# A change to a kernel

A Trainium2 kernel in raw Bass. Each change is traced through the code before it is run; then its result is given, and at the end why.

## The inputs

From the reference program:

~~~python
D_MODEL = 1024
BATCH = 1
SEQ = 512
DEPTH = 1
MEM_TOKENS = 256
N_MEM_HEADS = 4
DH_MEM = 128
MEM_WIDTH = N_MEM_HEADS * DH_MEM
N_DIFF_HEADS = 8
DH_DIFF = 64
DIFF_Q_WIDTH = N_DIFF_HEADS * 2 * DH_DIFF
DIFF_V_WIDTH = N_DIFF_HEADS * 2 * DH_DIFF
Q_BLOCK = 128
POOL_WINDOWS = (2, 4, 8, 16)
POOL_GROUPS = len(POOL_WINDOWS)
POOL_GROUP_WIDTH = 128
POOL_WIDTH = POOL_GROUPS * POOL_GROUP_WIDTH
N_BRANCHES = 3
IN_COLS = 2 * DIFF_Q_WIDTH + DIFF_V_WIDTH + POOL_WIDTH + MEM_WIDTH + N_BRANCHES * D_MODEL
D_FF = 2816
CONV_WIDTH = 3
NORM_EPS = 1e-6
DEPTH_2 = 2
GRID_W = 64
CTX_LEN = 256
HEAD_DIM = 64
ROPE_THETA = 10000.0
EPS = 1e-6
NEG_INF = -1e30
ATTN_SCALE = HEAD_DIM ** -0.5
A_HEADS = 8
A_KV_HEADS = 2
B_HEADS = 8
B_KV_HEADS = 2
B_WINDOW = 128
C_WIDTH = 512
C_CONV = 31
D_HEADS = 8
NA_KH = 8
NA_KW = 16
A_Q = A_HEADS * HEAD_DIM
A_KV = A_KV_HEADS * HEAD_DIM
B_Q = B_HEADS * HEAD_DIM
B_KV = B_KV_HEADS * HEAD_DIM
D_W = D_HEADS * HEAD_DIM
EVEN_IN = sum(EVEN_WIDTHS)
def setup_inputs(seed=0):
    out = dict(first_inputs(seed))
    for name, value in second_inputs(seed + 1).items():
        if name != "x":
            out[name + "_2"] = value
    return out
def setup_inputs(seed=0):
    import zlib
    import numpy as np
    out = dict(_drawn_inputs(seed))
    spreads = {}
    factors = {'lambda_k1': 3.181,
     'lambda_q2': 3.335,
     'norm_mem': 8.0,
     'conv_b': 3.311,
     'ctx_2': 5.928,
     'mod_b_2': 8.0,
     'norm_g_2': 8.0,
     'a_q_gain_2': 8.0,
     'a_k_gain_2': 8.0,
     'b_sink_2': 8.0,
     'c_dw_b_2': 42.828,
     'c_ln_g_2': 22.424,
     'c_ln_b_2': 57.481,
     'd_rpb_2': 8.0}
    for name, (base, spread) in spreads.items():
        noise = np.random.default_rng([zlib.crc32(name.encode()), seed]).standard_normal(out[name].shape)
        drawn = base * np.exp(spread * noise) if base else spread * noise
        out[name] = __import__('jax').numpy.asarray(drawn.astype(out[name].dtype))
    for name, factor in factors.items():
        out[name] = (out[name] * factor).astype(out[name].dtype)
    return out
~~~

## The kernel

This version passes the check below. Parts that the changes do not touch are left out, as marked.

~~~python
import math
from contextlib import contextmanager
import numpy as np
import concourse.bass as bass
from concourse import mybir
from concourse.alu_op_type import AluOpType as ALU
F32 = mybir.dt.float32
F32R = mybir.dt.float32r
ACT = mybir.ActivationFunctionType
AX = mybir.AxisListType.X
P = 128
EPS = 1e-6
D_MODEL, SEQ, MEM, CTX = 1024, 512, 256, 256
DT = D_MODEL // P
NB = SEQ // P
CB = CTX // P
ALL = CTX + SEQ
DIFF_HEADS, DIFF_DH = 8, 64
MEM_HEADS = 4
# ... lines 20 to 22 left out
D_FF, FT = 2816, 2816 // P
# ... lines 24 to 26 left out
CT = 512 // P
MASKED = -1e30
LARGE = 3e38
MOD_COLS = 256
# ... lines 31 to 36 left out
    at, places = 0, {}
    for name, n in ROWS.items():
        places[name] = at
# ... lines 40 to 76 left out
    q_col, k_col, _, used = near_columns()
# ... lines 78 to 96 left out
        self.at = {e: n + 1 for n, e in enumerate(self.events)}
# ... lines 98 to 101 left out
    def by(self, *event):
        event = event if len(event) > 1 else event[0]
        assert self.n < len(self.events) and self.events[self.n] == event, (self.name, event, self.events[self.n:self.n + 2])
        self.n += 1
        return self.sem, 1
ONE = lambda n: [1] * n
GATED_POOL = [1, 1, 2] * 4
JOBS = [("up_", ONE(4)), ("q", ONE(8)), ("k", ONE(8)), ("v", [0, 4] * 4), ("pg", GATED_POOL), ("qm", ONE(4)), ("km", ONE(4)),
        ("vm", [0, 2] * 2), ("agt", ONE(16)), ("mg", GATED_POOL), ("wo", ONE(8)), ("up", ONE(44)), ("dn", ONE(24)),
        ("qA", ONE(4)), ("kA", ONE(1)), ("vA", ONE(1)), ("kB", ONE(1)), ("qB", ONE(4)),
        ("vB", ONE(1)), ("ag", ONE(4)), ("bg", ONE(4)), ("wo2", ONE(8)),
        ("u0", ONE(4)), ("u1", ONE(4)), ("dq", ONE(4)), ("dk", ONE(4)), ("dv", [0, 6] * 2), ("dg", ONE(4)), ("cg", ONE(4)),
        ("wo3", ONE(8))]
# ... lines 115 to 123 stand in the diff
    return [(name, i) for i in range(start, n)]
def taken(table):
    return [(job, u) for job, pattern in table.items() for u, c in enumerate(pattern) if c != "-"]
def build(nc, a):
    PE, ACTE, DVE, POOL, SP = nc.tensor, nc.scalar, nc.vector, nc.gpsimd, nc.sync
    base = [(nc.sbuf_base + 63) // 64 * 64]
    def sb(name, shape, dt=F32):
        size = 4 * int(np.prod(shape[1:]))
        at = base[0]
        base[0] += (size + 63) // 64 * 64
        return nc.alloc_sbuf_tensor_at(name, shape, dt, offset=at)
# ... lines 135 to 137 left out
    xT = sb("x_T", [P, DT, SEQ])
    hhi, hlo = sb("h_hi", [P, DT, SEQ], F32R), sb("h_lo", [P, DT, SEQ], F32R)
    C0 = base[0]
    chi, clo = sb("c_hi", [P, DT, CTX], F32R), sb("c_lo", [P, DT, CTX], F32R)
    places, n_groups = row_places()
    cols = sb("cols", [P, n_groups * P])
# ... lines 144 to 150 stand in the diff
    modT = sb("mod_T", [P, 2, 24, 2])
    R0 = base[0]
    R_END = nc.sbuf_usable_end
    def region(at):
        pos = [at]
        def put(name, shape, dt=F32):
            size = 4 * int(np.prod(shape[1:]))
            t = nc.alloc_sbuf_tensor_at(name, shape, dt, offset=pos[0])
            pos[0] += (size + 63) // 64 * 64
            put.end = pos[0]
            assert put.end <= R_END, (name, put.end, R_END)
            return t
        return put
    ps = nc.alloc_psum_tensor("ps", [P, 8 * 512], F32)
    def bank(b, n=512, off=0, parts=P):
        return ps[0:parts, b * 512 + off:b * 512 + off + n]
# ... lines 167 to 169 left out
    def f(ap):
        return ap.bitcast(F32)
    eps = small[:, 0:1]
# ... lines 173 to 178 left out
    zero1 = small[:, 20:21]
    slopes = small[:, 24:32]
    sm = small[:, 48:80]
    hs, hrms = small[:, 96:128], small[:, 128:160]
    gsc = small[:, 160:192].rearrange("p (n t) -> p n t", n=4)
# ... lines 184 to 187 left out
    put = region(R0)
# ... lines 189 to 196 left out
    put = region(R0 + 16384)
    ahi, alo = put("a_hi", [P, DT, SEQ], F32R), put("a_lo", [P, DT, SEQ], F32R)
    yT = region(R0)("y_T", [P, DT, SEQ])
    put = region(F0)
    mhi, mlo = put("m_hi", [P, DT, MEM], F32R), put("m_lo", [P, DT, MEM], F32R)
    xin2 = region(F0)("x_again", [P, NB, D_MODEL])
    put = region(G0)
# ... lines 204 to 208 left out
    put = region(G0)
# ... lines 210 to 212 left out
    put = region(G0)
    kmT = put("km_T", [P, MEM_HEADS, MEM])
    vm = put("vm", [P, CB, MEM_HEADS * P])
    mod_sums = [[region(H0)("mod_sums0", [P, 2, MOD_COLS]), region(F0)("mod_sums0_odd", [P, 2, MOD_COLS])],
                [nc.alloc_sbuf_tensor_at("mod_sums1", [P, 2, MOD_COLS], F32, offset=C0 - 2048),
                 region(R0 + 90112)("mod_sums1_odd", [P, 2, MOD_COLS])]]
    min_ = region(H0 + 2048)("mem_in", [P, CB, D_MODEL])
    om = region(H0 + 2048)("om", [P, NB, MEM_HEADS * P])
    put = region(C0)
    xjunk = [put(f"x_squares{n}", [P, D_MODEL]) for n in range(4)]
    mod_raw = [nc.alloc_sbuf_tensor_at(f"mod_raw{p}", [P, DT * MOD_COLS], F32, offset=C0 + p * 8192) for p in range(2)]
    put = region(C0)
    sc2 = [put(f"diff_s{n}", [P, 2, SEQ]) for n in range(3)]
    aT = [put(f"diff_aT{n}", [P, SEQ]) for n in range(2)]
    put = region(C0)
# ... lines 228 to 231 left out
    put = region(R0)
    fhi, flo = put("f_hi", [P, FT, SEQ], F32R), put("f_lo", [P, FT, SEQ], F32R)
    put = region(C0)
    cbuf = [put(f"conv{n}", [P, SEQ]) for n in range(4)]
    gel = [put(f"gel{n}", [P, SEQ]) for n in range(2)]
    up_scale = put("up_scale", [P, SEQ])
# ... lines 238 to 243 stand in the diff
    kk_ = {x_: put(f"k_{x_}", [P, ALL]) for x_ in "AB"}
    kx_ = {x_: put(f"k_crossed_{x_}", [P, ALL]) for x_ in "AB"}
    v3 = {x_: put(f"v_{x_}", [P, ALL // P, P]) for x_ in "AB"}
    WORK2 = put.end
# ... lines 248 to 250 left out
    put = region(WORK2)
# ... lines 252 to 261 left out
    put = region(GATED_AT)
# ... lines 263 to 267 left out
    put = region(O0)
# ... lines 269 to 276 left out
    put = region(C0)
# ... lines 278 to 280 left out
    put = region(oend)
# ... lines 282 to 284 left out
    put = region(R0)
    dbias += [put(f"bias{n}", [P, W2]) for n in range(2, 4)]
    assert put.end <= O0
    put = region(O0 + 4 * CT * (SEQ + 2 * PADC + 2 + SEQ + SEQ))
    ohi, olo = put("o_hi", [P, DT, SEQ], F32R), put("o_lo", [P, DT, SEQ], F32R)
    put = region(C0)
    sg = [put(f"sg{n}", [P, SEQ]) for n in range(2)]
    pg = [put(f"pg{n}", [P, SEQ]) for n in range(2)]
# ... lines 293 to 299 stand in the diff
        wdiag[n] = put(f"diag_{n}", [P, width])
        wsq[n] = [put(f"square_{n}{i}", [P, width]) for i in range(2)]
# ... lines 302 to 304 left out
    for n, at in SUM_AT.items():
        put = region(at)
# ... lines 307 to 313 stand in the diff
    signals = []
    def signal(name, events):
        signals.append(Signal(nc, name, events))
        return signals[-1]
    first_chunk, n_chunks, chunk_last, round_after, n_tiles = {}, 0, [], {}, {}
    for job, ends in JOBS:
        first_chunk[job], u = n_chunks, 0
# ... lines 321 to 342 left out
    ctx_landed = nc.alloc_semaphore("ctx_landed")
# ... lines 344 to 353 left out
    chunk_lo = signal("chunk_lo", range(n_chunks))
    tile_done = signal("tile_done", [e for job, _ in JOBS for e in each(job, n_tiles[job])])
    freed_act = signal("freed_act", taken(BY_ACT))
    freed_dve = signal("freed_dve", taken(BY_DVE))
# ... lines 358 to 364 left out
    fm_turned = signal("fm_turned", each("c", DT))
    fm_act = signal("fm_act", each("c", DT))
    lam_summed = signal("lam_summed", ["sum", "row", "cols"])
    lam_exp = signal("lam_exp", [0])
    lam_spread = signal("lam_spread", [0])
# ... lines 370 to 390 stand in the diff
    maxed = signal("maxed", units)
# ... lines 392 to 423 left out
    product = signal("product", mods)
    mod_set = signal("mod_set", mods)
# ... lines 426 to 446 left out
    ffn_lo = signal("ffn_lo", range(FT))
# ... lines 448 to 483 left out
    def in_ring(name, tiles, emptied, banks=(0, 1, 2, 3)):
        for u in range(tiles):
            b = banks[u % len(banks)]
            BANK[name, u], BEFORE[name, u] = b, holder.get(b)
            EMPTIED[name, u] = emptied(u)
            holder[b] = (name, u)
# ... lines 490 to 502 left out
    in_ring("om", 4, lambda u: [ts_lo("om", u)], (2, 3))
    in_ring("mg", 16, by_table("mg"), TWO)
    in_ring("wo", 8, by_table("wo"))
# ... lines 506 to 512 stand in the diff
    in_ring("kB", 1, lambda u: [kv_taken("B", 0)], (0,))
    in_ring("qB", 4, by_table("qB"), (1, 0))
    in_ring("vB", 1, lambda u: [kv_taken("B", 1)], (6,))
    in_ring("wo2", 8, by_table("wo2"), (0, 1, 2))
    for name, n in (("u0", 4), ("u1", 4), ("dq", 4), ("dk", 4), ("dv", 12), ("cg", 4), ("wo3", 8)):
        in_ring(name, n, by_table(name), dict(dk=TWO, dv=(1, 3), cg=(1, 2, 3, 0)).get(name, (0, 1, 2, 3)))
    def ring_bank(name, u):
        return BANK[name, u]
    def wait_bank(name, u):
        if BEFORE[name, u]:
            for s in EMPTIED[BEFORE[name, u]]:
                PE.wait_ge(*s)
    def act_step(ins):
        ins.then_inc(act_chain, 1)
        chained["act"] += 1
    def act_after():
        ACTE.wait_ge(act_chain, chained["act"])
    def dve_step(ins):
        ins.then_inc(dve_chain, 1)
        chained["dve"] += 1
# ... lines 533 to 539 stand in the diff
    w_in, ev, od = a["w_in"][0], a["ev_w_in_2"][0], a["od_w_in_2"][0]
    D = D_MODEL
    def at_cols(w, start, end, width=P, r0=0, r1=D_MODEL):
        return [(w[r0:r1, c:c + width], (r1 - r0) // P, width) for c in range(start, end, width)]
    FF = D_FF
    SOURCES = dict(
        qm=at_cols(w_in, 3584, 4096), up_=at_cols(w_in, 3072, 3584), km=at_cols(a["w_mem_kv"][0], 0, 512),
        vm=at_cols(a["w_mem_kv"][0], 512, 1024), q=at_cols(w_in, 0, 1024), k=at_cols(w_in, 1024, 2048),
        v=at_cols(w_in, 2048, 3072), wo=at_cols(a["w_out"][0], 0, 1024),
        agt=[c for j in range(0, 1024, 256)
             for c in at_cols(w_in, 4096 + j, 4352 + j) + at_cols(a["w_attn_branch"][0], j, j + 256)],
        mg=[c for j in range(0, 1024, 256)
            for c in at_cols(w_in, 6144 + j, 6400 + j) + at_cols(a["w_mem_branch"][0], j, j + 256, 256, 0, 512)],
        pg=[c for j in range(0, 1024, 256)
            for c in at_cols(w_in, 5120 + j, 5376 + j) + at_cols(a["w_pool_branch"][0], j, j + 256, 256, 0, 512)],
        up=[c for i in range(FF // 256) for h in (0, FF) for c in at_cols(a["w_up"][0], h + 256 * i, h + 256 * i + 256)],
        dn=[c for t in range(8) for k in range(3)
            for c in at_cols(a["w_down"][0], P * t, P * t + P, P, 8 * k * P, min(8 * k + 8, FT) * P)],
        qA=at_cols(ev, 0, 512), qB=at_cols(ev, 1280, 1792), kA=at_cols(ev, 512, 640), vA=at_cols(ev, 640, 768), kB=at_cols(ev, 1792, 1920), vB=at_cols(ev, 1920, 2048),
        ag=at_cols(ev, 768, 1280), bg=at_cols(ev, 2048, 2560), wo2=at_cols(a["ev_w_out_2"][0], 0, 1024),
        u0=at_cols(od, 0, 256) + at_cols(od, 512, 768), u1=at_cols(od, 256, 512) + at_cols(od, 768, 1024),
        dq=at_cols(od, 1536, 2048), dk=at_cols(od, 2048, 2560), dv=at_cols(od, 2560, 3072), dg=at_cols(od, 3072, 3584),
        cg=at_cols(od, 1024, 1536), wo3=at_cols(a["od_w_out_2"][0], 0, 1024))
    CHUNKS = [c for job, _ in JOBS for c in SOURCES[job]]
    assert len(CHUNKS) == n_chunks
    def sp_chunk(c):
        src, kt, n = CHUNKS[c]
# ... lines 567 to 579 left out
        src = a["mod_w_2"][layer][:, m * MOD_COLS:(m + 1) * MOD_COLS]
        SP.dma_start(mod_raw[m % 2][:].rearrange("p (k n) -> p k n", k=DT),
                     src.rearrange("(k p) n -> p k n", p=P)).then_inc(mod_landed[m % 2], 16)
    def act_round(c):
        if c >= n_chunks:
            return
        p, n = c % PLACES, CHUNKS[c][1] * CHUNKS[c][2]
        ACTE.wait_ge(chunk_landed[p], 16 * (c // PLACES + 1))
        if c >= PLACES:
            ACTE.wait_ge(*tile_done(*chunk_last[c - PLACES]))
        ACTE.activation(whi[:, p, 0:n], raw[:, p, 0:n], ACT.Copy).then_inc(*chunk_hi.by(c))
    def pool_windows():
# ... lines 592 to 601 left out
        for g, w in enumerate(POOL_WINDOWS):
# ... lines 603 to 615 left out
            POOL.wait_ge(pool_step, steps[0])
            POOL.tensor_tensor(upT[:, g, POOL_PAD:], cur[:, POOL_PAD:], upT[:, g, POOL_PAD:],
                               ALU.subtract).then_inc(*windows.by(g))
            POOL.wait_ge(*windows(g))
            yield
    def pool_squares():
        total = wdiag["h2"][:]
        for t in range(1, DT):
            POOL.wait_ge(*squared("h2", t))
# ... lines 625 to 635 stand in the diff
            if c >= first_chunk["q"] + 4:
                next(means, None)
# ... lines 638 to 641 left out
    def chunk_views(c):
        _, kt, n = CHUNKS[c]
        return [t[:, c % PLACES, 0:kt * n].rearrange("p (k n) -> p k n", k=kt) for t in (whi, wlo)]
# ... lines 645 to 647 left out
    def mm3(out, whi_, wlo_, xhi_, xlo_, first, last, flip=False):
        for n, (w, x) in enumerate(((wlo_, xhi_), (whi_, xlo_), (whi_, xhi_))):
            l, r = (x, w) if flip else (w, x)
            ins = PE.matmul(out, l, r, start=first and n == 0, stop=last and n == 2)
        return ins
    def pe_idle(n, operand, b):
        for _ in range(n):
            PE.matmul(bank(b), operand[:, 0:P], operand[:, 0:SEQ])
    def pe_tile(job, u, xs, hi, lo, kt, ready=None, order=None):
        b = ring_bank(job, u)
        wait_bank(job, u)
        for n, (xh, xl, tok_) in enumerate(xs):
# ... lines 660 to 670 left out
    def pe_gemm(job, xs, ready=None, after_tile=None, first=0, order=None):
# ... lines 672 to 719 left out
    def dve_take(job, evict, long=lambda u: False):
        for u in range(n_tiles[job]):
            if long(u):
                yield
            evict(u)
            yield
# ... lines 726 to 738 left out
    def act_copy(job, u, dst, src, scale=1.0):
        ACTE.wait_ge(*tile_done(job, u))
        ACTE.activation(dst, src, ACT.Copy, scale=scale).then_inc(*freed_act.by(job, u))
    def dve_copy(job, u, dst, src, scale=None):
# ... lines 743 to 747 left out
    def run(steps):
        for _ in steps:
            pass
    X = [(hhi, hlo, SEQ)]
    M = [(mhi, mlo, MEM)]
    C = [(chi, clo, CTX)]
    XC = X + C
    TOKENS = dict(vm=[(mhi, mlo, b) for b in range(CB)], v=[(hhi, hlo, b) for b in range(NB)],
                  dv=[(chi, clo, b) for b in range(CB)] + [(hhi, hlo, b) for b in range(NB)])
    T_COPIED = dict(qm=(qmT, SEQ, 0, P ** -0.5), up_=(upT, SEQ, POOL_PAD, None), km=(kmT, MEM, 0, None))
    def act_copied(job):
        dst, n, at, scale = T_COPIED[job]
# ... lines 760 to 764 left out
        dst, n, at, scale = T_COPIED[job]
# ... lines 766 to 769 left out
    def act_tokens(job, dst, every=False):
# ... lines 771 to 775 left out
    def dve_tokens(job, dst):
        def evict(u):
            p, n = divmod(u, len(TOKENS[job]))
# ... lines 779 to 794 stand in the diff
            wait_bank(name, t)
            for k in range(NB):
                ins = PE.transpose(bank(ring_bank(name, t), P, k * P), block(t, k), ident[:])
            ins.then_inc(*ts_turned.by(name, t))
    def act_token_to_split(name, hi, n, gain=None):
        for t in range(n):
            ACTE.wait_ge(*ts_turned(name, t))
            if gain is None:
                ACTE.activation(hi[:, t, :], bank(ring_bank(name, t)), ACT.Copy).then_inc(*ts_hi.by(name, t))
            else:
                ACTE.activation(hi[:, t, :], bank(ring_bank(name, t)), ACT.Identity, scale=gain,
                                bias=zero1).then_inc(*ts_hi.by(name, t))
    def dve_token_to_split(name, hi, lo, n, gain=None):
        for t in range(n):
            DVE.wait_ge(*ts_hi(name, t))
            if gain is None:
                DVE.tensor_tensor(lo[:, t, :], bank(ring_bank(name, t)), f(hi[:, t, :]),
                                  ALU.subtract).then_inc(*ts_lo.by(name, t))
            else:
                DVE.scalar_tensor_tensor(lo[:, t, :], bank(ring_bank(name, t)), gain, f(hi[:, t, :]),
                                         ALU.mult, ALU.subtract).then_inc(*ts_lo.by(name, t))
    def act_squares(name, src, ready):
        for t in range(DT):
            ready(t)
# ... lines 819 to 826 stand in the diff
                                start=t == 0 and b == 0, stop=t == DT - 1, skip_group_check=True)
            ins.then_inc(*sqsum.by(name, t))
    def act_squares_summed(name, src):
        ACTE.activation(wdiag[name][:], src[:, 0, :], ACT.Square).then_inc(*squared.by(name, 0))
        for t in range(1, DT):
            if t >= 3:
                ACTE.wait_ge(*summed(name, t - 2))
            ACTE.activation(wsq[name][t % 2][:], src[:, t, :], ACT.Square).then_inc(*squared.by(name, t))
    def dve_squares_summed(name):
        for t in range(1, DT):
            DVE.wait_ge(*squared(name, t))
            if t >= 2:
                DVE.wait_ge(*summed(name, t - 1))
            DVE.tensor_tensor(wdiag[name][:], wdiag[name][:], wsq[name][t % 2][:],
                              ALU.add).then_inc(*summed.by(name, t))
    def sum_bank(name):
        return 4 if name == "c1" else 7
    def pe_sum_of_sum(name, sum_, last):
        PE.wait_ge(*last)
        nb = tokens(name) // P
        for b in range(nb):
            ins = PE.matmul(bank(sum_bank(name), 1, b), sum_[:, b * P:(b + 1) * P], ones[:, 0:1], start=b == 0, stop=True,
                            skip_group_check=True)
        ins.then_inc(*sqsum.by(name, DT - 1))
    def act_rms(name, preload=True, then=ACT.Exp):
        nb = tokens(name) // P
        if preload:
            ACTE.preload_act_table(ACT.Sqrt)
        ACTE.wait_ge(*sqsum(name, DT - 1))
        ACTE.activation(statistics(name)[0][:, 0:nb], bank(sum_bank(name), nb), ACT.Sqrt, scale=1.0 / D_MODEL,
                        bias=eps).then_inc(*rms.by(name))
        if then:
            ACTE.preload_act_table(then)
    def dve_rstd(name):
        nb = tokens(name) // P
        DVE.wait_ge(*rms(name))
        DVE.reciprocal(statistics(name)[1][:, 0:nb], statistics(name)[0][:, 0:nb]).then_inc(*rstd.by(name))
    def dve_diag(name):
        nb = tokens(name) // P
        DVE.wait_ge(*rstd(name))
        for b in range(nb):
            ins = DVE.scalar_tensor_tensor(wdiag[name][:, b * P:(b + 1) * P], ident[:], statistics(name)[1][:, b:b + 1],
                                           ones[:], ALU.mult, ALU.mult)
        ins.then_inc(*diag.by(name))
    def pe_spread(name, b):
        PE.wait_ge(*diag(name))
        PE.matmul(bank(b, tokens(name)), ones[:], wdiag[name][:]).then_inc(*spread.by(name))
    def strips(ap):
        return ap.rearrange("p (c r) -> p c r", r=8)
    def grid(ap):
# ... lines 877 to 886 stand in the diff
            else:
                ACTE.activation(to(hi[:, t, 0:n]), of(wtmp[name][t % 3][:]), ACT.Identity,
                                bias=shift_of(t)).then_inc(*n_hi.by(name, t))
    def dve_apply(name, src, hi, lo, b, gain_of, shift_of=None):
# ... lines 891 to 983 left out
        rms_, _ = statistics(name)
# ... lines 985 to 990 left out
        rms_, rstd_ = statistics(name)
# ... lines 992 to 1067 left out
        DVE.tensor_scalar(nsink, bank(4, 8, 1), -1.0, None, ALU.mult).then_inc(*lam_summed.by("cols"))
    def pe_first_projections():
        pe_x()
        up_ = pe_gemm("up_", X, ready=lambda n, k: PE.wait_ge(*n_lo("h", k)))
        for _ in range(4):
# ... lines 1073 to 1086 left out
        up_ = act_copied("up_")
        for _ in range(4):
# ... lines 1089 to 1097 left out
        up_ = dve_copied("up_")
        for _ in range(4):
# ... lines 1100 to 1111 left out
    def pe_attention(x_, us, probs, probsT, before=lambda s: None):
# ... lines 1113 to 1153 left out
    def dve_attention(x_, us, probsT, scale=1.0, before=lambda s: None):
# ... lines 1155 to 1202 left out
    def act_attention(x_, us, probs, probsT, scale=1.0, before=lambda s: None):
# ... lines 1204 to 1234 left out
    def dve_weigh(layer, m):
        DVE.wait_ge(mod_landed[m % 2], 16 * (layer * MOD_CHUNKS // 2 + m // 2 + 1))
        if m >= len(mod_sums[layer]):
            DVE.wait_ge(*product(layer, m - len(mod_sums[layer])))
        w = mod_raw[m % 2][:].rearrange("p (k n) -> p k n", k=DT)
        at = chained["dve"]
        for k in range(DT):
            for n in range(2):
                out, c = mod_sum(layer, m)[:, n, :], cond[:, k, n:n + 1]
                if k == 0:
                    dve_step(DVE.scalar_tensor_tensor(out, w[:, k, :], c, zero1.to_broadcast([P, MOD_COLS]), ALU.mult, ALU.add))
                else:
                    DVE.wait_ge(dve_chain, at + 2 * k + n - 1)
                    ins = DVE.scalar_tensor_tensor(out, w[:, k, :], c, out, ALU.mult, ALU.add)
                    if (k, n) == (DT - 1, 1):
                        ins.then_inc(*weighed.by(layer, m))
                    else:
                        dve_step(ins)
    def mod_bank(layer, m):
        return (7, 3)[m % 2] if layer == 1 and m >= MOD_LATE else 4 + m % 2
    def pe_product(layer, m):
        PE.wait_ge(*weighed(layer, m))
        if m >= 2:
            PE.wait_ge(*mod_set(layer, m - 2))
        for o in range(2):
            for n in range(2):
                ins = PE.matmul(bank(mod_bank(layer, m), 1, 2 * o + n), mod_sum(layer, m)[:, n, o * P:(o + 1) * P], ones[:, 0:1])
        ins.then_inc(*product.by(layer, m))
    def dve_mod_set(layer, m):
        DVE.wait_ge(*product(layer, m))
        for o in range(2):
            t = layer * 3 * DT + 2 * m + o
            ins = DVE.tensor_scalar(mod_flat[:, t, :], bank(mod_bank(layer, m), 2, 2 * o), col("mod_b_2", t), None, ALU.add)
        ins.then_inc(*mod_set.by(layer, m))
# ... lines 1269 to 1366 left out
    def act_gated_branch(job, after=lambda u: None, before_branch=lambda: None):
# ... lines 1368 to 1381 left out
    def dve_gated_branch(job, after=lambda u: None, before_branch=lambda: None):
# ... lines 1383 to 1429 left out
        ACTE.wait_ge(*tile_done("pg", 15))
# ... lines 1431 to 1439 left out
            DVE.tensor_scalar(mdiag[:, b, :], ident[:], statistics("mem")[1][:, b:b + 1], None,
                              ALU.mult).then_inc(*diag.by("mem", b))
        for t in range(DT):
            DVE.wait_ge(*n_hi("mem", t))
            DVE.scalar_tensor_tensor(mlo[:, t, :], bank(ring_bank("mem", t), MEM), col("norm_mem", t), f(mhi[:, t, :]),
                                     ALU.mult, ALU.subtract).then_inc(*n_lo.by("mem", t))
# ... lines 1446 to 1491 left out
        at = pe_gated_branch("agt", [(ahi, alo, SEQ)], DT, lambda: pe_token_to_split(
            "ao", lambda t, k: qT[:, t, k * P:(k + 1) * P], DT, lambda t: head_scaled(t)),
            lambda n, k: PE.wait_ge(*ts_lo("ao", k)))
        for _ in range(5):
# ... lines 1496 to 1502 left out
        ACTE.activation(hrms, hs, ACT.Sqrt, scale=1.0 / P, bias=eps).then_inc(*head_rms.by(0))
# ... lines 1504 to 1604 left out
    UP_FIRST = 3
    def pe_up_first():
        views = [chunk_views(first_chunk["up"] + u) for u in range(UP_FIRST)]
        for k in range(DT):
            if k + 3 < DT:
                pe_x_back(k + 3)
            PE.wait_ge(*n_lo("h2", k))
            for u, (hi, lo) in enumerate(views):
                if k == 0:
                    PE.wait_ge(*chunk_lo(first_chunk["up"] + u))
                    wait_bank("up", u)
# ... lines 1616 to 1621 stand in the diff
        up = pe_gemm("up", X, first=UP_FIRST)
        next(up)
        pe_spread("h2", 5)
        run(up)
        for c in range(24):
            u, kk = divmod(c, 3)
            PE.wait_ge(*chunk_lo(first_chunk["dn"] + c))
            hi, lo = chunk_views(first_chunk["dn"] + c)
            if kk == 0:
                wait_bank("dn", u)
            for k in range(min(8, FT - 8 * kk)):
                kf = 8 * kk + k
                if u == 0:
# ... lines 1635 to 1646 stand in the diff
            t = 2 * i + u % 2 + (FT if u >= 2 else 0)
            w, j = cbuf[u][:], 2 * i + u - 2
# ... lines 1649 to 1651 left out
            if i >= 1 and u >= 2:
                ACTE.wait_ge(*ffn_lo(j - 2))
            ACTE.activation(w, bank(ring_bank("up", n)), ACT.Identity, scale=col("conv_w", t + 4 * FT),
                            bias=col("conv_b", t)).then_inc(*ffn_id.by(n))
            if n:
                finish(n - 1)
        def finish(n):
# ... lines 1659 to 1665 left out
            else:
                ACTE.wait_ge(*ffn_prod(j))
                ACTE.activation(fhi[:, j, :], w, ACT.Copy).then_inc(*ffn_hi.by(j))
        run(act_take("up", evict))
        finish(2 * FT - 1)
        ACTE.preload_act_table(ACT.Sqrt)
        ACTE.dma_start(cin[:], a["ctx_2"][0].rearrange("(b p) d -> p b d", p=P)).then_inc(ctx_landed, 16)
# ... lines 1673 to 1678 stand in the diff
            ACTE.wait_ge(*tile_done("dn", c))
            ACTE.activation(ydn[:, u, :], b, ACT.Copy)
            if u >= 2:
                ACTE.wait_ge(*summed("down", u - 2))
# ... lines 1683 to 1688 stand in the diff
            t = 2 * i + u % 2 + (FT if u >= 2 else 0)
            w, j = cbuf[u], 2 * i + u - 2
            b = bank(ring_bank("up", n))
            DVE.wait_ge(*tile_done("up", n))
# ... lines 1693 to 1710 left out
        def remainder(n):
            i, u = divmod(n, 4)
            w, j = cbuf[u], 2 * i + u - 2
            if u >= 2:
                DVE.wait_ge(*ffn_hi(j))
                DVE.tensor_tensor(flo[:, j, :], w[:], f(fhi[:, j, :]), ALU.subtract).then_inc(*ffn_lo.by(j))
        run(dve_take("up", evict))
        gate(2 * FT - 1)
# ... lines 1719 to 1734 stand in the diff
    def shift(layer, cond_):
        return lambda t: modT[:, layer, t, cond_:cond_ + 1]
    def modulated_gain(layer, cond_):
        return lambda t: gsc[:, 2 * layer + cond_, t:t + 1]
# ... lines 1739 to 1764 left out
    def act_keys_values(x_, u):
        job = "kv"[u] + x_
        dst, b = (vT_ if u else kk_)[x_], ring_bank(job, 0)
# ... lines 1768 to 1771 left out
        ACTE.activation(dst[:, 0:CTX], bank(7 if job == "vB" else 4 + b, CTX), ACT.Copy).then_inc(*kv_taken.by(x_, u))
        act_round(first_chunk[job] + 3)
    def act_values(x_, b):
        ACTE.wait_ge(*v_turned(x_))
        for n in range(2):
            first, last = 4 * n, min(4 * n + 4, ALL // P)
            ins = ACTE.activation(v3[x_][:, first:last, :], bank(b + n, (last - first) * P).rearrange("p (k n) -> p k n", n=P),
# ... lines 1779 to 1808 stand in the diff
            PE.matmul(bank(6, 512, 0, 10), gat[:, n, :], w[:, 0:512], start=n == 0, stop=n == 4)
# ... lines 1810 to 1849 left out
        next(pairs_)
        next(at)
# ... lines 1852 to 1870 stand in the diff
        for dst, src in ((gat[:], a["t_head_gather"].rearrange("p (n c) -> p n c", n=5)),
                         (spr[:], a["t_head_spread"].rearrange("p (n c) -> p n c", n=5)), (cosT[:], a["t_rope_cos"]),
                         (sinT[:], a["t_rope_sin"]), (rotm[:], a["t_rotate"])):
# ... lines 1874 to 1880 stand in the diff
        ACTE.wait_ge(*kv_taken("A", 0))
        ACTE.wait_ge(*q_gathered(0))
        ACTE.activation(sq_tile[0][:], kk_["A"][:], ACT.Square).then_inc(*q_squared.by(4))
# ... lines 1884 to 1886 left out
        ACTE.activation(rms10[0:10, :], ps[0:10, 6 * 512:6 * 512 + ALL], ACT.Sqrt, bias=eps[0:10],
                        scale=1.0).then_inc(*head_rms10.by(0))
# ... lines 1889 to 1897 left out
    def act_cross_keys(x_):
# ... lines 1899 to 1923 stand in the diff
        at = dve_take("qB", lambda u: dve_copy("qB", u, qT3["B"][:, u, 0:CTX], bank(4 + ring_bank("qB", u), CTX),
# ... lines 1925 to 2486 left out
        def ready(n, k):
            PE.wait_ge(*(g_lo("cg", k) if k < 4 else g_lo("dg", k - 4)))
# ... lines 2489 to 2554 left out
        SP.wait_ge(out_stored, 16 * NB)
    def sync_program():
# ... lines 2557 to 2563 stand in the diff
            if c in mod_at:
                sp_mod(*mod_at[c])
            if c == first_chunk["wo"] + 4:
                SP.wait_ge(*tile_done("mg", 15))
# ... lines 2568 to 2638 left out
~~~

## The check

Each version is built for the chip and then run in the instruction-level simulator with its race detector on. The run must end, and the outputs must be finite and agree with the reference within bounds. A version can fail by a data race, a semaphore race, a deadlock, NaN or inf, wrong values, a read of memory that it has not written, or a refusal by the build. The simulator fills memory that was never written with NaN and refuses most reads of bytes that still belong to an earlier tile.

## Change 1, to the kernel above

~~~diff
--- before.py
+++ after.py
@@ -115,9 +115,8 @@
 BY_ACT = dict(up_="-A-A", q="A" * 8, k="A" * 8, v="A" * 16, pg="AA--" * 4, qm="-A-A", km="-A-A", vm="-A-A", agt="AA--" * 4,
               mg="AA--" * 4, wo="A" * 8, dn="A" * 8, qA="AAAA", qB="AAAA", u0="--AA", u1="--AA", dq="AAAA", dk="AAAA",
               dv="A" * 12)
-BY_DVE = dict(up_="D-D-", pg="--DD" * 4, qm="D-D-", km="D-D-", vm="D-D-", agt="--DD" * 4, mg="--DD" * 4, qA="DDDD",
-              qB="DDDD", wo2="D" * 8, u0="DD--", u1="DD--", cg="DDDD", wo3="D" * 8)
-NORMS = ("h", "mem", "mix", "h2", "ffn", "hx0", "c0", "hx1", "c1", "final")
+BY_DVE = dict(up_="D-D-", pg="--DD" * 4, qm="D-D-", km="D-D-", vm="D-D-", agt="--DD" * 4, mg="--DD" * 4, qB="DDDD", wo2="D" * 8, u0="DD--", u1="DD--", cg="DDDD", wo3="D" * 8)
+NORMS = ("h", "mem", "mix", "h2", "ffn", "hx0", "hx1", "c1", "final")
 MOD_CHUNKS = 3 * D_MODEL // MOD_COLS
 MOD_LATE = 2 * D_MODEL // MOD_COLS
 def each(name, n, start=0):
@@ -144,7 +143,7 @@
     ident = sb("ident", [P, P])
     ones = sb("ones", [P, P])
     small = sb("small", [P, 256])
-    stat = sb("statistics", [P, len(NORMS) + 1, 8])
+    stat = sb("statistics", [P, len(NORMS) + 2, 8])
     rowvec = sb("rowvec", [1, 16])
     djunk = nc.alloc_sbuf_tensor_at("diff_squares", [P, 2, P], F32, offset=base[0])
     lamrow = sb("lamrow", [1, 4, DIFF_DH])
@@ -238,6 +237,7 @@
     ydn = nc.alloc_sbuf_tensor_at("y_down", [P, DT, SEQ], F32, offset=C0 - 2 * 16384)
     cin = nc.alloc_sbuf_tensor_at("ctx_in", [P, CB, D_MODEL], F32, offset=C0 - 16384)
     cT = nc.alloc_sbuf_tensor_at("ctx_T", [P, DT, CTX], F32, offset=R0)
+    cin2 = nc.alloc_sbuf_tensor_at("ctx_again", [P, CB, D_MODEL], F32, offset=R0 + 71680)
     put = region(R0 + 4 * DT * CTX)
     qT3 = {x_: put(f"q_{x_}", [P, 4, ALL]) for x_ in "AB"}
     GATED_AT = put.end
@@ -293,7 +293,7 @@
     put = region(O0)
     sqc = [put(f"lsq{n}", [P, SEQ]) for n in range(CT)]
     tok = region(O0)("out_tok", [P, NB, D_MODEL])
-    WORK_AT = dict(h2=R0 + 20480, hx0=WORK2, c0=WORK2 + 12288, hx1=R0 + 14336, c1=R0 + 49152)
+    WORK_AT = dict(h2=R0 + 20480, hx0=WORK2, hx1=R0 + 14336, c1=R0 + 49152)
     wdiag, wsq, wtmp = {}, {}, {}
     for n, at in WORK_AT.items():
         put, width = region(at), CTX if n in ("c0", "c1") else SEQ
@@ -307,7 +307,7 @@
         acc[n] = put(f"sum_{n}", [P, SEQ])
         asq[n] = [put(f"sum_square_{n}{i}", [P, SEQ]) for i in range(2)]
     for n in ("mix", "ffn"):
-        put = region(C0)
+        put = region(C0 if n == "mix" else GATED_AT)
         wdiag[n] = put(f"diag_{n}", [P, SEQ])
         wtmp[n] = [put(f"scaled_{n}{i}", [P, SEQ]) for i in range(2)]
     wdiag["hx1"], wdiag["final"] = acc["layer"], acc["final"]
@@ -370,21 +370,31 @@
     cols_turned = signal("cols_turned", range(n_groups))
     cols_set = signal("cols_set", range(n_groups))
     cond_turned = signal("cond_turned", [0])
-    squared = signal("squared", [e for n in ("h2", "hx0", "c0", "layer", "c1", "final") for e in each(n, DT)])
-    summed = signal("summed", [(n, t) for n in ("mix", "down", "c0", "layer", "c1", "final")
-                               for t in range(n in ("c0", "c1"), DT)])
+    squared = signal("squared", [e for n in ("h2", "hx0", "layer", "c1", "final") for e in each(n, DT)])
+    summed = signal("summed", [(n, t) for n in ("mix", "down", "layer", "c1", "final")
+                               for t in range(n == "c1", DT)])
     h2_summed = signal("h2_summed", range(1, DT))
     cleared = signal("cleared", ["mix", "down", "layer", "final"])
     sqsum = signal("sqsum", [(n, t) for n in NORMS[2:] for t in (range(DT) if n == "hx0" else (DT - 1,))])
     by_block = each("h", NB) + each("mem", CB)
-    rms = signal("rms", by_block + list(NORMS[2:]))
-    rstd = signal("rstd", by_block + list(NORMS[2:]))
+    by_rows = by_block + ["mix", "h2"] + each("c0", CB) + list(NORMS[4:])
+    rms = signal("rms", by_rows)
+    rstd = signal("rstd", by_rows)
     diag = signal("diag", by_block + list(NORMS[2:-1]))
     spread = signal("spread", NORMS[2:-1])
-    applied = ("h2", "hx0", "c0", "hx1", "c1")
+    applied = ("h2", "hx0", "hx1", "c1")
     n_scaled = signal("n_scaled", [e for n in applied[1:] for e in each(n, DT)])
     n_hi = signal("n_hi", [e for n in ("h", "mem") + applied for e in each(n, DT)])
     n_lo = signal("n_lo", [e for n in ("h", "mem") + applied for e in each(n, DT)])
+    c_scaled = signal("c_scaled", range(DT))
+    c_turned = signal("c_turned", range(DT))
+    c_hi = signal("c_hi", range(DT))
+    c_lo = signal("c_lo", range(DT))
+    rows_normed = signal("rows_normed", range(CB))
+    gains_set = signal("gains_set", range(2))
+    qa_ctx = signal("qa_ctx", range(4))
+    qa_ctx_taken = signal("qa_ctx_taken", range(4))
+    again_ctx_landed = nc.alloc_semaphore("ctx_again_landed")
     x_added = signal("x_added", each("mix", DT) + each("ffn", DT))
     units = [("mem", s) for s in range(16)]
     scored = signal("scored", units)
@@ -506,7 +516,6 @@
     in_ring("x", 8, lambda u: [x_added("mix", u)], (4, 5, 3))
     in_ring("up", 44, lambda u: [ffn_tap(u)])
     in_ring("dn", 8, by_table("dn"))
-    in_ring("c", 8, lambda u: [fm_act("c", u)])
     in_ring("qA", 4, by_table("qA"))
     in_ring("kA", 1, lambda u: [kv_taken("A", 0)], (0,))
     in_ring("vA", 1, lambda u: [kv_taken("A", 1)], (1,))
@@ -533,7 +542,7 @@
     def dve_after():
         DVE.wait_ge(dve_chain, chained["dve"])
     def statistics(name):
-        i = (NORMS + ("ln",)).index(name)
+        i = (NORMS + ("ln", "c0")).index(name)
         return stat[:, i, 0:4], stat[:, i, 4:8]
     def tokens(name):
         return CTX if name in ("mem", "c0", "c1") else SEQ
@@ -625,11 +634,16 @@
             if t >= 2:
                 POOL.wait_ge(*h2_summed(t - 1))
             POOL.tensor_tensor(total, total, wsq["h2"][t % 2][:], ALU.add).then_inc(*h2_summed.by(t))
+    def pool_c(t):
+        POOL.wait_ge(*c_hi(t))
+        POOL.tensor_tensor(clo[:, t, :], c_work(t), f(chi[:, t, :]), ALU.subtract).then_inc(*c_lo.by(t))
     def gpsimd_program():
         means = pool_windows()
         for c in range(n_chunks):
             if c == first_chunk["up"] + 4:
                 pool_squares()
+            for t in C_CHUNKS.get(c - first_chunk["dn"] - 3, ()):
+                pool_c(t)
             p, n = c % PLACES, CHUNKS[c][1] * CHUNKS[c][2]
             POOL.wait_ge(*chunk_hi(c))
             POOL.tensor_tensor(wlo[:, p, 0:n], raw[:, p, 0:n], f(whi[:, p, 0:n]), ALU.subtract).then_inc(*chunk_lo.by(c))
@@ -779,16 +793,17 @@
             if n % 2 == 0:
                 dve_copy(job, u, dst[:, n, p * 256:(p + 1) * 256], bank(ring_bank(job, u), 256))
         return dve_take(job, evict)
-    def pe_feature_major(name, src, nb, waits):
-        for t in range(DT):
-            waits(t)
-            b = t % 4
-            for k in range(nb):
-                ins = PE.transpose(bank(b, P, k * P), src[:, k, t * P:(t + 1) * P], ident[:])
-            ins.then_inc(*fm_turned.by(name, t))
-    def act_feature_major(name, dst, nb, t):
-        ACTE.wait_ge(*fm_turned(name, t))
-        ACTE.activation(dst[:, t, :], bank(t % 4, nb * P), ACT.Copy).then_inc(*fm_act.by(name, t))
+    def ctx_back_bank(t):
+        return (6, 4)[t // 2 % 2], t % 2 * CTX
+    def pe_ctx_back(t):
+        b, at = ctx_back_bank(t)
+        for k in range(CB):
+            ins = PE.transpose(bank(b, P, at + k * P), cin2[:, k, t * P:(t + 1) * P], ident[:])
+        ins.then_inc(*fm_turned.by("c", t))
+    def act_ctx_back(t):
+        b, at = ctx_back_bank(t)
+        ACTE.wait_ge(*fm_turned("c", t // 2 * 2 + 1))
+        ACTE.activation(cT[:, t, :], bank(b, CTX, at), ACT.Copy).then_inc(*fm_act.by("c", t))
     def pe_token_to_split(name, block, n, first):
         for t in range(n):
             PE.wait_ge(*first(t))
@@ -819,8 +834,10 @@
             if t >= 2:
                 ACTE.wait_ge(*sqsum(name, t - 2))
             ACTE.activation(wsq[name][t % 2][:], src[:, t, :], ACT.Square).then_inc(*squared.by(name, t))
-    def pe_sum_squares(name):
+    def pe_sum_squares(name, between={}):
         for t in range(DT):
+            if t in between:
+                between[t]()
             PE.wait_ge(*squared(name, t))
             for b in range(NB):
                 ins = PE.matmul(bank(7, 1, b), wsq[name][t % 2][:, b * P:(b + 1) * P], ones[:, 0:1],
@@ -877,10 +894,11 @@
         return ap.rearrange("p (r c) -> p c r", r=8)
     def orders(name):
         return (strips, grid) if name == "hx1" else (lambda ap: ap, lambda ap: ap)
-    def act_apply(name, hi, shift_of=None):
+    def act_apply(name, hi, shift_of=None, beside=lambda t: None):
         n = tokens(name)
         to, of = orders(name)
         for t in range(DT):
+            beside(t)
             ACTE.wait_ge(*n_scaled(name, t))
             if shift_of is None:
                 ACTE.activation(hi[:, t, 0:n], wtmp[name][t % 3][:], ACT.Copy).then_inc(*n_hi.by(name, t))
@@ -1616,6 +1634,8 @@
                 ins = mm3(bank(ring_bank("up", u)), hi[:, k], lo[:, k], hhi[:, k, :], hlo[:, k, :], k == 0, k == DT - 1)
                 if k == DT - 1:
                     ins.then_inc(*tile_done.by("up", u))
+    C_TURNS = {(20, 1): 0, (20, 3): 1, (20, 5): 2, (21, 1): 3, (21, 3): 4, (21, 5): 5, (22, 1): 6, (22, 3): 7}
+    C_CHUNKS = {20: (0, 1, 2), 21: (3, 4, 5), 22: (6, 7)}
     def pe_ffn():
         pe_up_first()
         pe_sum_of_sum("h2", wdiag["h2"], h2_summed(DT - 1))
@@ -1635,12 +1655,42 @@
                     PE.wait_ge(*ffn_lo(kf))
                 ins = mm3(bank(ring_bank("dn", u)), hi[:, k, :], lo[:, k, :], fhi[:, kf, :], flo[:, kf, :], kf == 0,
                           kf == FT - 1)
+                if (c, k) in C_TURNS:
+                    pe_c_turn(C_TURNS[c, k])
             ins.then_inc(*tile_done.by("dn", c))
-            if kk == 0 and u:
-                pe_product(1, u - 1)
-        pe_product(1, MOD_LATE - 1)
+            if c % 2 and 3 <= c < 3 + 2 * MOD_LATE:
+                pe_product(1, (c - 3) // 2)
+        run(pe_qa_ctx(0))
         pe_sum_of_sum("ffn", acc["down"], summed("down", DT - 1))
+        at = pe_qa_ctx(1)
+        for _ in range(DT // 2):
+            next(at)
         pe_spread("ffn", 6)
+        run(at)
+        run(pe_qa_ctx(2))
+    def pe_c_turn(t):
+        if t < 2:
+            PE.wait_ge(*rows_normed(CB - 1))
+        else:
+            PE.wait_ge(*c_scaled(t - 2))
+        for k in range(CB):
+            ins = PE.transpose(bank(6 + t % 2, P, k * P), cin[:, k, t * P:(t + 1) * P], ident[:])
+        ins.then_inc(*c_turned.by(t))
+    def pe_qa_ctx(u):
+        c = first_chunk["qA"] + u
+        PE.wait_ge(*chunk_lo(c))
+        hi, lo = chunk_views(c)
+        if u == 0:
+            PE.wait_ge(*mod_set(1, MOD_LATE - 1))
+        if u >= 2:
+            PE.wait_ge(*qa_ctx_taken(u - 2))
+        for k in range(DT):
+            if u == 0:
+                PE.wait_ge(*c_lo(k))
+            ins = mm3(bank(4 + u % 2, CTX), hi[:, k, :], lo[:, k, :], chi[:, k, :], clo[:, k, :], k == 0, k == DT - 1)
+            if k == DT - 1:
+                ins.then_inc(*qa_ctx.by(u))
+            yield
     def act_ffn():
         def evict(n):
             i, u = divmod(n, 4)
@@ -1673,6 +1723,12 @@
         ACTE.wait_ge(*cleared("down"))
         def evict_down(c):
             u, kk = divmod(c, 3)
+            if c == 13:
+                act_c_rms()
+            if c == 17:
+                act_c_rows()
+            for t in C_CHUNKS.get(c, ()):
+                act_c(t)
             if kk < 2:
                 return
             b = bank(ring_bank("dn", u))
@@ -1683,6 +1739,35 @@
             ACTE.activation(asq["down"][u % 2][:], b, ACT.Square).then_inc(*freed_act.by("dn", u))
         run(act_take("dn", evict_down))
         act_rms("ffn", False, None)
+        ACTE.wait_ge(*tile_done("dn", 23))
+        ACTE.dma_start(cin2[:], a["ctx_2"][0].rearrange("(b p) d -> p b d", p=P)).then_inc(again_ctx_landed, 16)
+        act_round(first_chunk["qA"] + 3)
+    def act_c_rms():
+        rms_, _ = statistics("c0")
+        ACTE.wait_ge(ctx_landed, 16)
+        for b in range(CB):
+            act_step(ACTE.activation(ps[:, 6 * 512:8 * 512], cin[:, b, :], ACT.Square, accum_out=hs[:, 16 + b:17 + b]))
+            act_after()
+            ACTE.activation(rms_[:, b:b + 1], hs[:, 16 + b:17 + b], ACT.Sqrt, scale=1.0 / D_MODEL,
+                            bias=eps).then_inc(*rms.by("c0", b))
+    def act_c_rows():
+        for b in range(CB):
+            ACTE.wait_ge(*rstd("c0", b))
+            ACTE.activation(cin[:, b, :], cin[:, b, :], ACT.Identity, scale=statistics("c0")[1][:, b:b + 1],
+                            bias=zero1).then_inc(*rows_normed.by(b))
+    def c_work(t):
+        return mod_sums[1][t // 2 % 2][:, t % 2, :]
+    def act_c(t):
+        if t == 0:
+            ACTE.wait_ge(*product(1, MOD_LATE - 1))
+            ACTE.wait_ge(*gains_set(0))
+        if t >= 4:
+            ACTE.wait_ge(*c_lo(t - 4))
+        ACTE.wait_ge(*c_turned(t))
+        ACTE.activation(c_work(t), bank(6 + t % 2, CTX), ACT.Identity, scale=modulated_gain(0, 1)(t),
+                        bias=shift(0, 1)(t)).then_inc(*c_scaled.by(t))
+        ACTE.wait_ge(*c_scaled(t))
+        ACTE.activation(chi[:, t, :], c_work(t), ACT.Copy).then_inc(*c_hi.by(t))
     def dve_ffn():
         def evict(n):
             i, u = divmod(n, 4)
@@ -1719,16 +1804,21 @@
         remainder(2 * FT - 1)
         DVE.wait_ge(*tile_done("up", 43))
         dve_clear("down")
+        dve_gains(0)
         for c in range(24):
             u, kk = divmod(c, 3)
-            if kk == 0:
-                dve_weigh(1, u)
-                if u:
-                    dve_mod_set(1, u - 1)
+            if c % 2 == 0 and 4 <= c < 4 + 2 * MOD_LATE:
+                dve_mod_set(1, c // 2 - 2)
+            if c % 2 == 0 and c < 2 * MOD_LATE:
+                dve_weigh(1, c // 2)
+            if c == 15:
+                for b in range(CB):
+                    DVE.wait_ge(*rms("c0", b))
+                    DVE.reciprocal(statistics("c0")[1][:, b:b + 1],
+                                   statistics("c0")[0][:, b:b + 1]).then_inc(*rstd.by("c0", b))
             if kk == 2:
                 DVE.wait_ge(*freed_act("dn", u))
                 dve_add_square("down", u)
-        dve_mod_set(1, MOD_LATE - 1)
         dve_rstd("ffn")
         dve_diag("ffn")
         dve_add_normed("ffn", ydn, "norm_ffn_post")
@@ -1779,30 +1869,48 @@
                                   ACT.Copy)
         ins.then_inc(*v_taken.by(x_))
     def pe_even_projections():
-        def ctx_bank(t):
-            if t == 0:
-                PE.wait_ge(ctx_landed, 16)
-            wait_bank("c", t)
-        pe_feature_major("c", cin, CB, ctx_bank)
-        pe_sum_squares("hx0")
+        at = pe_qa_ctx(3)
+        views = [chunk_views(first_chunk["qA"] + u) for u in range(4)]
+        for t in range(DT):
+            PE.wait_ge(*squared("hx0", t))
+            for b in range(NB):
+                ins = PE.matmul(bank(7, 1, b), wsq["hx0"][t % 2][:, b * P:(b + 1) * P], ones[:, 0:1],
+                                start=t == 0 and b == 0, stop=t == DT - 1, skip_group_check=True)
+            ins.then_inc(*sqsum.by("hx0", t))
+            if t < 4:
+                next(at)
+                next(at)
+        PE.wait_ge(again_ctx_landed, 16)
+        PE.wait_ge(*x_added("ffn", DT - 1))
+        pe_ctx_back(0)
+        pe_ctx_back(1)
+        PE.wait_ge(*qa_ctx_taken(2))
+        pe_ctx_back(2)
+        pe_ctx_back(3)
+        for u in range(4):
+            wait_bank("qA", u)
+        pe_idle(8, views[3][0].rearrange("p k n -> p (k n)"), 0)
+        PE.wait_ge(*qa_ctx_taken(3))
         pe_spread("hx0", 5)
-        for n, (xh, xl, tok_) in enumerate(XC):
-            if n == 1:
-                pe_sum_of_sum("c0", wdiag["c0"], summed("c0", DT - 1))
-                pe_spread("c0", 6)
+        pe_idle(6, views[3][0].rearrange("p k n -> p (k n)"), 0)
+        def qa_step(u, k):
+            hi, lo = views[u]
+            ins = mm3(bank(ring_bank("qA", u)), hi[:, k, :], lo[:, k, :], hhi[:, k, :], hlo[:, k, :], k == 0, k == DT - 1)
+            if k == DT - 1:
+                ins.then_inc(*tile_done.by("qA", u))
+        for k in range(DT // 2):
+            PE.wait_ge(*n_lo("hx0", k))
             for u in range(4):
-                c = first_chunk["qA"] + u
-                PE.wait_ge(*chunk_lo(c))
-                hi, lo = chunk_views(c)
-                if n == 0:
-                    wait_bank("qA", u)
-                for k in range(DT):
-                    if u == 0:
-                        PE.wait_ge(*n_lo(("hx0", "c0")[n], k))
-                    ins = mm3(bank(ring_bank("qA", u) + 4 * n, tok_), hi[:, k, :], lo[:, k, :], xh[:, k, 0:tok_],
-                              xl[:, k, 0:tok_], k == 0, k == DT - 1)
-                if n == 1:
-                    ins.then_inc(*tile_done.by("qA", u))
+                qa_step(u, k)
+        for u in range(4):
+            if u < 2:
+                PE.wait_ge(*fm_act("c", 2 * u + 1))
+                pe_ctx_back(2 * u + 4)
+                pe_ctx_back(2 * u + 5)
+            for k in range(DT // 2, DT):
+                PE.wait_ge(*n_lo("hx0", k))
+                qa_step(u, k)
+        PE.wait_ge(*fm_act("c", DT - 1))
         def gather(n):
             w = sq_tile[n % 4]
             PE.wait_ge(*q_squared(n))
@@ -1852,19 +1960,22 @@
         return pairs_
     KEYS_FIRST = (4, 0, 1, 2, 3)
     def act_even_projections():
-        for t in range(DT):
-            if t == 0:
-                ACTE.wait_ge(*ffn_lo(FT - 1))
-            act_feature_major("c", cT, CB, t)
-        act_round(first_chunk["qA"] + 3)
-        act_squares("hx0", xT, lambda t: ACTE.wait_ge(*x_added("ffn", t)))
+        def take_ctx(u):
+            ACTE.wait_ge(*qa_ctx(u))
+            ACTE.activation(qT3["A"][:, u, 0:CTX], bank(4 + u % 2, CTX), ACT.Copy).then_inc(*qa_ctx_taken.by(u))
+        def ready(t):
+            ACTE.wait_ge(*x_added("ffn", t))
+            if t in (3, 6):
+                take_ctx(t // 3 + 1)
+        take_ctx(0)
+        take_ctx(1)
+        act_squares("hx0", xT, ready)
         act_rms("hx0", False)
-        act_apply("hx0", hhi, shift(0, 0))
-        ACTE.wait_ge(*fm_act("c", DT - 1))
-        act_squares_summed("c0", cT)
-        act_rms("c0")
-        act_apply("c0", chi, shift(0, 1))
+        act_apply("hx0", hhi, shift(0, 0), lambda t: act_ctx_back(t - 4) if t >= 4 else None)
         def evict_a(u):
+            if u < 2:
+                act_ctx_back(2 * u + 4)
+                act_ctx_back(2 * u + 5)
             ACTE.wait_ge(*tile_done("qA", u))
             ACTE.activation(qT3["A"][:, u, CTX:], bank(ring_bank("qA", u)), ACT.Copy).then_inc(*freed_act.by("qA", u))
         run(act_take("qA", evict_a))
@@ -1874,7 +1985,6 @@
             ACTE.dma_start(dst, src).then_inc(rope_landed, 16)
         ACTE.dma_start(band[:], a["t_band"]).then_inc(band_landed, 16)
         ACTE.wait_ge(*freed_act("qA", 3))
-        ACTE.wait_ge(*freed_dve("qA", 3))
         for n in range(4):
             ACTE.activation(sq_tile[n][:], A_tiles[n], ACT.Square).then_inc(*q_squared.by(n))
         act_keys_values("A", 0)
@@ -1899,25 +2009,19 @@
         ACTE.wait_ge(*roped(x_, 4))
         ACTE.activation(kx_[x_][HEAD:2 * HEAD, :], kk_[x_][0:HEAD, :], ACT.Copy)
         ACTE.activation(kx_[x_][0:HEAD, :], kk_[x_][HEAD:2 * HEAD, :], ACT.Copy).then_inc(*keys_crossed.by(x_))
+    def dve_gains(layer):
+        DVE.wait_ge(*mod_set(layer, (MOD_CHUNKS, MOD_LATE)[layer] - 1))
+        for cn in range(2):
+            g0 = places["norm_g_2"] + layer * DT
+            ins = DVE.scalar_tensor_tensor(gsc[:, 2 * layer + cn, :], modT[:, layer, DT:2 * DT, cn], 1.0,
+                                           cols[:, g0:g0 + DT], ALU.add, ALU.mult)
+        ins.then_inc(*gains_set.by(layer))
     def dve_even_projections():
-        DVE.wait_ge(*mod_set(1, MOD_LATE - 1))
-        for layer in range(2):
-            for cn in range(2):
-                g0 = places["norm_g_2"] + layer * DT
-                dve_step(DVE.scalar_tensor_tensor(gsc[:, 2 * layer + cn, :], modT[:, layer, DT:2 * DT, cn], 1.0,
-                                                  cols[:, g0:g0 + DT], ALU.add, ALU.mult))
+        dve_gains(1)
         dve_rstd("hx0")
-        dve_after()
+        DVE.wait_ge(*gains_set(1))
         dve_diag("hx0")
         dve_apply("hx0", xT, hhi, hlo, 5, modulated_gain(0, 0), shift(0, 0))
-        dve_squares_summed("c0")
-        dve_rstd("c0")
-        dve_diag("c0")
-        dve_apply("c0", cT, chi, clo, 6, modulated_gain(0, 1), shift(0, 1))
-        def evict_a(u):
-            DVE.wait_ge(*tile_done("qA", u))
-            DVE.tensor_copy(qT3["A"][:, u, 0:CTX], bank(4 + ring_bank("qA", u), CTX)).then_inc(*freed_dve.by("qA", u))
-        run(dve_take("qA", evict_a))
         DVE.wait_ge(*head_rms10(0))
         DVE.reciprocal(inv10[0:10, :], rms10[0:10, :]).then_inc(*head_inv10.by(0))
         DVE.wait_ge(rope_landed, 5 * 16)
@@ -2557,7 +2661,7 @@
         sp_start()
         sp_inputs()
         mod_at = {first_chunk["q"] + 2 * m: (0, m) for m in range(MOD_CHUNKS)}
-        mod_at.update({first_chunk["dn"] + max(3 * m + 2, 4): (1, m) for m in range(MOD_LATE)})
+        mod_at.update({first_chunk["dn"] + max(2 * m + 4, 4 + m): (1, m) for m in range(MOD_LATE)})
         mod_at.update({first_chunk["wo2"] + n: (1, MOD_LATE + m) for m, n in enumerate((4, 5, 8, 9))})
         for c in range(PLACES, n_chunks):
             sp_chunk(c)
~~~

### Trace

1. Hunks in order.
- BY_DVE loses `qA`, NORMS loses "c0", and `stat` and `statistics` gain an extra slot.
- `cin2` sits at R0+71680, and work "c0" goes.
- The "ffn" diag moves from C0 to GATED_AT.
- Signals: `rms`/`rstd` get c0 rows, and c_scaled, c_turned, c_hi, c_lo, rows_normed, gains_set, qa_ctx and qa_ctx_taken are new.
- Ring "c" goes.
- `pool_c` enters the Pool chunk loop.
- New transposes `pe_ctx_back` (banks 6, 4) and `pe_c_turn` (banks 6, 7).
- `dn` gets products on odd c, then `pe_qa_ctx` (banks 4, 5).
- ACT gets act_c_rms, act_c_rows, act_c and a second context DMA.
- DVE gets a new mod cadence and `dve_gains`.
- The qA projection is rebuilt, and the SP mod times move.

2. Statistics and signal orders. NORMS now has 9 names, `(NORMS + ("ln", "c0"))` gives 11, and `stat` has 9+2 = 11 slots. `by_rows` runs mix, h2, c0 0, c0 1, ffn, hx0. ACT issues h2 in the up phase, c0 at c==13 and ffn after dn; DVE takes c0 at c==15. `range(n == "c1", DT)` is range(True, 8), so 1..7. The `by` assertions hold for these.

3. Addresses. `fhi` is R0..45056 and `flo` is 45056..90112. The two `qT3` tiles take 8192..32768, so GATED_AT is 32768 and the ffn diag and temporaries end at 38912, inside `fhi`. Their first write, `dve_diag("ffn")`, follows sqsum("ffn"), a matmul issued after every dn matmul, and matmuls complete in program order according to the Trainium skill on TensorE. WORK2 is 32768+18432 = 51200, and hx0's six 2048-byte tiles end at 63488. `cin2` occupies 71680..79872. Its DMA follows `ACTE.wait_ge(*tile_done("dn", 23))`, so `flo` is dead by then.

4. Can chi and clo hit mod data? `mod_raw` 0 and 1 lie at C0 and C0+8192, exactly chi and clo. act_c(0) waits product(1, 7), which waits weighed(1, 7), so all eight weighings have finished. acc["down"] was already live beside mod_raw and cannot lie there. `c_work` uses mod_sums slots t%4, whose last PE readers are products 6 and 7, behind the same wait. Slot reuse: act_c(4) waits c_lo(0).

5. Mod cadence. DVE weighs m at c=2m (0..14), PE products come after c=2m+3 (3..17), and DVE sets m at c=2m+4 (4..18): eight each. Product m waits mod_set(m-2), made at DVE c=2m just before weigh m. At c=4, DVE sets 0 (product after PE c=3, needing only weighed 0), then weighs 2. SP issues load m at dn+2m+4 (4, 6, ..., 18). PLACES and the waits inside sp_mod are left out. If a place frees at chunk_lo four back, load m needs chunk_lo(dn+2m), which PE has passed by tile 2m+3. No cycle shows.

6. Context row norm on ACT. At c==13 ACT squares each half of cin into `ps[:, 6*512:8*512]`, 1024 fp32 words over banks 6 and 7. dn uses banks 0..3 and products use 4 and 5, so nothing else touches 6 and 7. `act_after()` covers the accumulator read before Sqrt. DVE reciprocal at c=15 has behind it freed_act("dn", 4), from ACT c=14; ACT's c==17 wait on rstd is therefore reachable. The in-place scaling of cin is followed by rows_normed, which PE awaits.

7. Turns, first trips. At (20,1) and (20,3) PE turns 0 and 1 into banks 6 and 7 after rows_normed(1). At (20,5), which exists because kk=2 has 22-16 = 6 steps, turn 2 waits c_scaled(0). Does ACT reach act_c(0) while PE is inside tile 20? evict_down(20) calls act_c before waiting tile 20. act_take's round position is left out; evict_down(19) itself waits for nothing later than tile 19. act_c(0) also needs product 7 (c=17) and gains_set(0), made before DVE's dn loop. gains_set(0) also follows mod_set(0, 11), which orders the shift read.

8. Turns, middle and last. At evict 21 act_c(3) needs turn 3 at (21,1), which needs c_scaled(1). act_c(4) needs c_lo(0), which Pool makes on reaching c=dn+23, needing c_hi 0..2 from evict 20. Turn 5 needs c_scaled(3), from the same ACT step earlier. At evict 22 act_c(7) needs c_lo(3), made by Pool at c=qA after chunk_lo(dn+23). Its chunk_hi does not depend on evict 22 if rounds lead by three, as `act_round(first_chunk["qA"] + 3)` suggests. Pool reads only SBUF. The chain unwinds.

9. qA context products. pe_qa_ctx(0) waits mod_set(1, 7), freeing banks 4 and 5, and c_lo up to 7. That last wait also proves banks 6 and 7 read, so the ffn sum in 7 and spread in 6 are safe. u=2 waits taken(0); ACT takes 0 and 1 before act_squares. u=3 takes eight `next` calls over t=0..3, needing squared 0..3; ACT's take_ctx(3) comes at ready(6), and ready(3) takes u=2, already issued. ACT's own sqsum(t-2) waits are met. The qT3 writes land in dead `fhi`.

10. Raw context back. Bank 6 for turns 0 and 1 follows x_added("ffn", 7), so DVE has read the spread. Bank 4 follows qa_ctx_taken(2). Bank 5 for hx0's spread follows qa_ctx_taken(3). ACT reads after the odd turn of each pair, so PE's two turns of a pair and ACT's reads of them never share the bank. Turns 4, 5 wait fm_act 1 and turns 6, 7 wait fm_act 3, both produced in act_apply t=5 and t=7. act_apply t=4 needs fm_turned 1, issued before the spread. The final fm_act(7) wait frees banks 4 and 6.

11. Removed waits. The ffn_lo wait before writing cT is subsumed, because x_added follows all dn. freed_dve("qA", 3) guarded a DVE copy that ACT now makes, ahead of freed_act("qA", 3) on its in-order queue. With ring "c" gone, qA's banks follow dn 4..7, released by freed_act. `pe_idle` writes bank 0 only after wait_bank and reads chunk qA+3, whose lo is awaited; the first qa_step starts anew there.

12. hlo overlays cin and mod_sums1. DVE writes hlo only after spread hx0, which PE issues after c_lo(7) and all turns. That closes the last overlap.

13. Weighing. The riskiest access is the write of chi over mod_raw, closed by `ACTE.wait_ge(*product(1, MOD_LATE - 1))`; the riskiest order is the turn loop among PE, ACT and Pool, which unwinds. No printed line fails; the residue is in omitted rounds and layouts. The forecast is that the version should pass.

Verdict before the run: it passes the check (chance of passing: 80 in 100).

### Result

The version passed the check. It also gave the right result on a Trainium2 chip.

## Why change 1 passed

A near version failed with a data race:

~~~text
PsumBankConflict: PSUM bank conflict (core 0): PE WRITE(ps) and the earlier Activation READ(ps) both use PSUM bank 4, partitions 0-31, and nothing orders them: the earlier instruction is Activation instruction #646 and engine PE is only synchronized with Activation instructions through #639.
Prior Instruction I-12907 : ACT Activation wait:S[fm_turned]>=8 out=[dt.float32@ctx_T_131_set+1792:[[2048, 128], [1, 256]]] in=[dt.float32@ps_set+2304:[[4096, 128], [1, 256]], 0, 1, 0] func=ActivationFunctionType.Copy  update:S[fm_act]++1
[cut]
~~~

From that version to this one:

~~~diff
--- before.py
+++ after.py
@@ -1911,4 +1911,5 @@
                 PE.wait_ge(*n_lo("hx0", k))
                 qa_step(u, k)
+        PE.wait_ge(*fm_act("c", DT - 1))
         def gather(n):
             w = sq_tile[n % 4]
@@ -1973,5 +1974,7 @@
         act_apply("hx0", hhi, shift(0, 0), lambda t: act_ctx_back(t - 4) if t >= 4 else None)
         def evict_a(u):
-            act_ctx_back(u + 4)
+            if u < 2:
+                act_ctx_back(2 * u + 4)
+                act_ctx_back(2 * u + 5)
             ACTE.wait_ge(*tile_done("qA", u))
             ACTE.activation(qT3["A"][:, u, CTX:], bank(ring_bank("qA", u)), ACT.Copy).then_inc(*freed_act.by("qA", u))
~~~

The weakest place is the handover of PSUM bank 4. `pe_ctx_back(6)` and `pe_ctx_back(7)` write it, `act_ctx_back` reads it back into `cT`, and PE then moves on to the key projection, which likely writes bank 4 again (`4 + b` with b = 0 for `kA`). PE passes that point only through `PE.wait_ge(*fm_act("c", DT - 1))`, placed before `gather`.

The near version lacks that wait. Its ACT read in the message has output `ctx_T` at +1792, which is tile 7 (7 x 256), and input at word 2304 = 4 x 512 + 256, the second half of bank 4. That is `act_ctx_back(7)`. It waited `fm_turned` >= 8 and raised `fm_act`, but PE was ordered with ACT only through #639, not #646. There the read came in `evict_a(3)`, through `act_ctx_back(u + 4)`. The pairing for `u < 2` moves it to `evict_a(1)`, so the new wait is met earlier. The added wait itself gives the order; the wait alone, without the pairing, was not run.

The rule comes from the message (same bank, same partitions, nothing orders them) and from the Trainium skill on PSUM bank collisions. The message does not name PE's writing instruction.

The trace in hindsight. The forecast was right. Step 10 decided it: it names the final `fm_act` wait as what frees banks 4 and 6, which is the line the near version lacked. Step 13 ranks the `chi` write and the turn loop as riskiest, while the near run broke at bank 4. One slip has no effect: step 1 says that `stat` gains an extra slot, but it has 11 slots before (10 + 1) and 11 after (9 + 2), since c0 only moves out of `NORMS`. Recounted and holding: 11 statistics slots, 51200 and 63488, `cin2` 71680..79872, eight weighings, products and sets, and six steps in tile 20. Steps 4 (place of `acc["down"]`), 5 (places in the chunk ring), 7 and 8 (rounds three ahead) rested partly on left-out lines; the pass settles those doubts for this version.

To carry over. When a change parks transposes in PSUM banks that a later step reuses, check that the writing engine waits for the last reader of each bank, not merely for the reads that earlier bank turns required.
